# A change to a kernel

A Trainium2 kernel in Tile. Each change is traced through the code before it is run; then its result is given, and at the end why.

## The inputs

From the reference program:

~~~python
D_MODEL = 1024
BATCH = 1
SEQ = 512
DEPTH = 1
CHUNK = 64
N_META = 16
Q_BLOCK = 128
HEAD_DIM = 64
ROPE_DIM = HEAD_DIM // 4
ROPE_THETA = 500000.0
SB_HEADS = 8
DSA_HEADS = 8
KV_LATENT = 128
NOPE_DIM = HEAD_DIM - ROPE_DIM
IDX_HEADS = 8
IDX_DIM = 64
TOPK_MAX = 256
N_GROUPS = 4
EXP_PER_GROUP = 8
N_EXPERTS = N_GROUPS * EXP_PER_GROUP
TOP_E = 2
D_EXPERT = 512
EXPERT_BLOCK = 128
NORM_EPS = 1e-6
SB_W = SB_HEADS * HEAD_DIM
DSA_W = DSA_HEADS * HEAD_DIM
SPLITS = (SB_W, SB_W, SB_W, DSA_W, KV_LATENT, ROPE_DIM, IDX_HEADS * IDX_DIM, IDX_DIM, IDX_HEADS, D_MODEL, D_MODEL)
IN_WIDTH = 3 * SB_W + DSA_W + KV_LATENT + ROPE_DIM + IDX_HEADS * IDX_DIM + IDX_DIM + IDX_HEADS + 2 * D_MODEL
kernel_name = "hybrid_sb_dsa_hmoe_meta"
_drawn_inputs = setup_inputs
def setup_inputs(seed: int = 0) -> dict:
    key = jax.random.key(seed)
    ks = jax.random.split(key, 20)
    f32 = jnp.float32
    nrm = lambda k, shape, s: jax.random.normal(k, shape, f32) * s
    return {
        "x": nrm(ks[0], (BATCH, SEQ, D_MODEL), 1.0),
        "meta_tokens": nrm(ks[1], (N_META, D_MODEL), 1.0),
        "norm_mix_g": 1.0 + nrm(ks[2], (DEPTH, D_MODEL), 0.02),
        "w_in": nrm(ks[3], (DEPTH, D_MODEL, IN_WIDTH), D_MODEL ** -0.5),
        "w_uk": nrm(ks[4], (DEPTH, DSA_HEADS, KV_LATENT, NOPE_DIM), KV_LATENT ** -0.5),
        "w_uv": nrm(ks[5], (DEPTH, DSA_HEADS, KV_LATENT, HEAD_DIM), KV_LATENT ** -0.5),
        "w_up_a": nrm(ks[6], (DEPTH, SB_W, D_MODEL), SB_W ** -0.5),
        "w_up_b": nrm(ks[7], (DEPTH, DSA_W, D_MODEL), DSA_W ** -0.5),
        "w_o": nrm(ks[8], (DEPTH, D_MODEL, D_MODEL), D_MODEL ** -0.5),
        "norm_ffn_g": 1.0 + nrm(ks[9], (DEPTH, D_MODEL), 0.02),
        "w_group": nrm(ks[10], (DEPTH, D_MODEL, N_GROUPS), D_MODEL ** -0.5),
        "b_group": nrm(ks[11], (DEPTH, N_GROUPS), 0.01),
        "w_router": nrm(ks[12], (DEPTH, D_MODEL, N_EXPERTS), D_MODEL ** -0.5),
        "b_router": nrm(ks[13], (DEPTH, N_EXPERTS), 0.01),
        "w1": nrm(ks[14], (DEPTH, N_EXPERTS, D_MODEL, D_EXPERT), D_MODEL ** -0.5),
        "w3": nrm(ks[15], (DEPTH, N_EXPERTS, D_MODEL, D_EXPERT), D_MODEL ** -0.5),
        "w2": nrm(ks[16], (DEPTH, N_EXPERTS, D_EXPERT, D_MODEL), D_EXPERT ** -0.5),
        "norm_final_g": 1.0 + nrm(ks[17], (D_MODEL,), 0.02),
    }
def setup_inputs(seed=0):
    import zlib
    import numpy as np
    out = dict(_drawn_inputs(seed))
    spreads = {}
    factors = {'b_group': 3.206, 'b_router': 3.251, 'norm_final_g': 2.873}
    for name, (base, spread) in spreads.items():
        noise = np.random.default_rng([zlib.crc32(name.encode()), seed]).standard_normal(out[name].shape)
        drawn = base * np.exp(spread * noise) if base else spread * noise
        out[name] = __import__('jax').numpy.asarray(drawn.astype(out[name].dtype))
    for name, factor in factors.items():
        out[name] = (out[name] * factor).astype(out[name].dtype)
    return out
~~~

## The kernel

This version passes the check below. Parts that the changes do not touch are left out, as marked.

~~~python
from contextlib import ExitStack
import numpy as np
import concourse.bass as bass
import concourse.tile as tile
from concourse import mybir
from concourse._compat import with_exitstack
F32 = mybir.dt.float32
F32R = mybir.dt.float32r
F16 = mybir.dt.float16
BF16 = mybir.dt.bfloat16
I32 = mybir.dt.int32
U32 = mybir.dt.uint32
# ... lines 13 to 15 left out
D = 1024
T = 512
# ... lines 18 to 24 stand in the diff
EPS = 1e-6
NEG = -1e30
SLOT = 4224
CAP = 64
MAX_OV = 16
O_QA, O_KA, O_VA, O_QB, O_CKV, O_QI, O_KI, O_GA, O_GB = 0, 512, 1024, 1536, 2048, 2192, 2704, 2776, 3800
# ... lines 31 to 57 left out
def halves(n):
    return [(0, n)] if n <= 512 else [(0, n // 2), (n // 2, n)]
class Body:
    def __init__(self, ctx, tc, aps):
# ... lines 62 to 65 left out
        self.big = ent(tc.tile_pool(name="big", bufs=1))
        self.sm = ent(tc.tile_pool(name="sm", bufs=2))
        self.ps = ent(tc.tile_pool(name="ps", bufs=1, space=bass.MemoryType.PSUM))
        self.dr = ent(tc.tile_pool(name="dr", bufs=1, space=bass.MemoryType.DRAM))
# ... lines 70 to 74 left out
    def nm(self, s):
        self.n += 1
        return f"{s}{self.n}"
    def R(self, shape, dt=F32, s="r"):
# ... lines 79 to 87 stand in the diff
        return self.ps.tile([128, 512], F32, name=self.nm("tr"), tag="tr", bufs=2)
    def av(self):
        return self.ps.tile([128, 512], F32, name=self.nm("av"), tag="av", bufs=1)
    def S(self, shape, dt=F32, s="s", bufs=2, tag=None):
        return self.sm.tile(shape, dt, name=self.nm(s), tag=tag or s, bufs=bufs)
    def C(self, shape, dt=F32, s="c"):
        return self.cp.tile(shape, dt, name=self.nm(s), tag=self.nm(s), bufs=1)
    def queue(self, shape, *pieces):
        self.loads.append((shape, pieces))
# ... lines 97 to 104 left out
    def take(self):
        self.run_ahead(max(self.ahead, 1))
        t = self.issued[self.taken]
        self.issued[self.taken] = None
# ... lines 109 to 122 stand in the diff
            self.nc.scalar.activation(hi, src, AF.Copy)
            self.nc.vector.tensor_tensor(lo, src, hi.bitcast(F32), ALU.subtract)
        else:
            self.nc.scalar.activation(hi, src, AF.Copy, scale=scale)
            self.nc.vector.scalar_tensor_tensor(lo, src, scale, hi.bitcast(F32), op0=ALU.mult, op1=ALU.subtract)
    def setup(self):
# ... lines 129 to 137 left out
        self.srope = self.C([128, 128], F32R, "srope")
# ... lines 139 to 141 left out
        self.gat = [self.dr.tile([128, 8, 512], F32, name=f"gate{i}", tag=f"gate{i}") for i in range(2)]
        self.u2d = self.dr.tile([T, D], F32, name="u2d", tag="u2d")
        self.y2d = self.dr.tile([2 * T, D], F32, name="y2d", tag="y2d")
        win = a["w_in"].rearrange("(c p) n -> p c n", p=128)
        def unit(*cols):
            for kh in range(2):
                pc, at = [], 0
                for c0, n in cols:
                    pc.append((lambda t, at=at, n=n: t[:, :, at:at + n],
# ... lines 151 to 177 stand in the diff
                for kp in range(2):
                    self.queue([128, 2, 512], (lambda t: t, v[:, 2 * kp:2 * kp + 2, 512 * nh:512 * nh + 512]))
        v = a["w_o"].rearrange("(c p) n -> p c n", p=128)
        for nh in range(2):
# ... lines 182 to 190 left out
    def expert_pieces(self, w1, w3, w2):
# ... lines 192 to 197 left out
        for g in range(4):
            r.append(([128, 1, 1024], v[:, g:g + 1, :]))
# ... lines 200 to 206 stand in the diff
        nc.vector.tensor_scalar(ms[:rows], ss[:rows], 1.0 / D, EPS, op0=ALU.mult, op1=ALU.add)
# ... lines 208 to 210 left out
    def stage_u(self):
        nc, a = self.nc, self.a
# ... lines 213 to 226 stand in the diff
            x, rows = (xs[b], 128) if b < NB else (xm, NM)
# ... lines 228 to 230 left out
            if b < NB:
                for q in range(2):
# ... lines 233 to 235 left out
                    for i in range(2):
                        c0 = NM + 128 * b
                        self.pair_split(self.uH[2 * q + i][:, :, c0:c0 + 128], self.uL[2 * q + i][:, :, c0:c0 + 128],
                                        p[:, 256 * i:256 * i + 256].rearrange("p (c n) -> p c n", c=2))
            else:
                p = self.tr()
                for i in range(8):
                    nc.tensor.transpose(p[:, 16 * i:16 * i + 16], xn[:NM, 128 * i:128 * i + 128], self.idt[:NM, :NM])
# ... lines 244 to 251 stand in the diff
                nc.vector.tensor_copy(um[:, 2 * i:2 * i + 2].rearrange("p c (r m) -> p c r m", r=4)[:, :, :, 0:NM],
                                      u[i][:, :, 0:NM].bitcast(F32).unsqueeze(2).to_broadcast([128, 2, 4, NM]))
    def ust(self, c, b):
        if b < NB:
            cols = slice(NM + 128 * b, NM + 128 * b + 128)
            return self.uH[c // 2][:, c % 2, cols], self.uL[c // 2][:, c % 2, cols]
        return self.umH[:, c, :], self.umL[:, c, :]
    def proj_nat(self, blocks, n, evac):
        nc = self.nc
        w = [self.split(self.take(), n if n < 256 else None) for _ in range(2)]
        for i, b in enumerate(blocks):
# ... lines 263 to 265 left out
            for c in range(8):
                hi, lo = w[c // 4]
                sh, sl = self.ust(c, b)
# ... lines 269 to 292 stand in the diff
        v = [i[:, :n].rearrange(f"p ({' '.join(names)}) -> p {' '.join(names)}", **kw) for i in t]
        nc.gpsimd.tensor_tensor(v[0], x1, cos, ALU.mult)
        nc.gpsimd.tensor_tensor(v[1], x2, sin, ALU.mult)
# ... lines 296 to 299 left out
    def cossin(self, b0, nb):
        r = []
        for c in (C_COS, C_SIN):
            r.append(self.cs[:, c + 8 * b0:c + 8 * (b0 + nb)].rearrange("p (b f) -> p b f", b=nb))
# ... lines 304 to 318 stand in the diff
            kr, ki = c[:, :, 128:144], c[:, :, 144:208]
# ... lines 320 to 327 left out
        self.kr = self.R([128, NK], F32R, "kr")
        self.kiHL = self.R([128, 2, NK], F32R, "kiHL")
        self.ckv = self.R([128, 2, NK], F32R, "ckv")
        self.ckm = self.C([128, 2, 128], F32R, "ckm")
        for j in range(3):
# ... lines 333 to 338 left out
            for q, c0, n in ((p, NM, T), (pm, 0, NM)):
# ... lines 340 to 342 left out
                else:
                    t = self.kiHL if j == 1 else self.ckv
                    self.pair_split(t[:, 0, c0:c0 + n], t[:, 1, c0:c0 + n], q[:, :n])
            if j == 2:
# ... lines 347 to 353 stand in the diff
        for i in range(2):
            for bb in range(2):
                x = t[i][:, bb].rearrange("p (h f) -> p h f", h=8)
                cos, sin = self.cossin(2 * i + bb, 1)
                self.rope(x[:, :, 0:8], x[:, :, 8:16], x[:, :, 0:8], x[:, :, 8:16],
                          cos.to_broadcast([128, 8, 8]), sin.to_broadcast([128, 8, 8]), [128, 8, 8])
        return t
    def q_pair_from_nat(self, t, g, scale):
        p = self.tr()
        for b in range(4):
# ... lines 364 to 370 stand in the diff
            nc.scalar.activation(q[s, i], p[s], AF.Copy, scale=scale)
            nc.vector.scalar_tensor_tensor(q[d, i], p[s], scale, q[s, i].bitcast(F32), op0=ALU.mult, op1=ALU.subtract)
        return q
    def logits(self, q, i, j, hl, diag=False):
        nc = self.nc
        r = []
        nk = NM + 128 * (j + 1)
        for x0, x1 in halves(nk):
            p = self.mm()
            st = q[:, i, 128 * j:128 * j + 128]
            d = diag and x1 == nk
            nc.tensor.matmul(p[:, :x1 - x0], st, hl[:, 0, x0:x1], start=True, stop=False)
            nc.tensor.matmul(p[:, :x1 - x0], st, hl[:, 1, x0:x1], start=False, stop=not d)
            if d:
                nc.tensor.matmul(p[:, x1 - x0 - 128:x1 - x0], self.idb, self.maskb, start=False, stop=True)
            r.append((x0, x1, p[:, :x1 - x0]))
        return r
    OFF = [0, 144, 416, 816]
    def stage_scores(self):
        nc = self.nc
        self.sc = self.C([128, 1344], F32, "score")
        nat = self.nat_q()
        for g in range(4):
            q = self.q_pair_from_nat(nat, g, 1.0)
            for i in range(2):
# ... lines 396 to 402 stand in the diff
                        if h == 0:
                            nc.vector.tensor_scalar(o, r[:, :x1 - x0], w, 0.0, op0=ALU.mult, op1=ALU.add)
                        else:
                            nc.vector.scalar_tensor_tensor(o, r[:, :x1 - x0], w, o, op0=ALU.mult, op1=ALU.add)
        for j in range(4):
            o = self.OFF[j] + NM + 128 * j + 64
# ... lines 409 to 421 stand in the diff
        vm = self.R([128, 8, 128], F32R, "VM")
        self.nc.gpsimd.memset(vm.bitcast(F32), 0.0)
        return v, vm
    def v_put(self, v, vm, b, p, h0, nh):
# ... lines 426 to 428 left out
        else:
            for par in range(2):
                rows = slice(64 * par, 64 * par + 64)
                t = vm[rows, h0:h0 + nh, :].rearrange("p (g r) f -> p g r f", r=2)[:, :, par, :]
                s = src[rows].rearrange("p (g r) f -> p g r f", r=2)[:, :, par, :]
# ... lines 434 to 440 stand in the diff
                                  a[j][:, :, 0:NM].unsqueeze(2).to_broadcast([128, 2, 2, NM]))
# ... lines 442 to 452 stand in the diff
            nc.tensor.matmul(o, vm[:, h, :], mt, start=True, stop=False)
            for kt in range(4):
                n = 128 * (4 - kt)
                p = self.tr()
# ... lines 457 to 549 stand in the diff
        for b in range(5):
            p = self.mm()
# ... lines 552 to 554 left out
                s = [self.ckm[:, k, :] for k in range(2)]
# ... lines 556 to 637 stand in the diff
        for b in range(NB):
# ... lines 639 to 645 stand in the diff
        nc.scalar.dma_start(wr[:, :, 4:36], a["w_router"].rearrange("(p c) n -> p c n", p=128))
        br = self.C([128, 36], F32, "br")
        nc.scalar.dma_start(br[:, 0:4], a["b_group"].partition_broadcast(128))
        nc.scalar.dma_start(br[:, 4:36], a["b_router"].partition_broadcast(128))
        self.g2, self.wr, self.br = g2, wr, br
        for nh in range(2):
# ... lines 652 to 663 left out
    def route(self, b):
        nc, cs = self.nc, self.cs
        if b == 0:
# ... lines 667 to 671 left out
            nc.gpsimd.memset(self.onesb, 1.0)
# ... lines 673 to 683 stand in the diff
            for i in range(4):
                nc.tensor.transpose(p[:, 128 * i:128 * i + 128], uv[:, 4 * q + i, :], self.idt)
            (nc.scalar.copy if q else nc.vector.tensor_copy)(ut[q].rearrange("p c n -> p (c n)"), p)
# ... lines 687 to 693 stand in the diff
        lg = self.S([128, 36], F32, "lg")
        nc.vector.tensor_tensor(lg, lq[:, 0:36], self.br, ALU.add)
# ... lines 696 to 715 left out
        gi = softmax_top(lg[:, 0:4], 4, g8)
# ... lines 717 to 727 left out
        gt = self.S([128, 2], F32, "gt")
# ... lines 729 to 742 left out
    def slots(self):
        nc, cs = self.nc, self.cs
        cnt = self.av()[:, 0:32]
# ... lines 746 to 763 stand in the diff
        look(cs[:, C_PAR:C_PAR + 32], par)
        look(cs[:, C_COL:C_COL + 32], col)
# ... lines 766 to 796 left out
        nc.vector.tensor_tensor(self.tok, tp[:, 32:64], emp, ALU.add)
        self.dst = self.C([128, 32], I32, "dst")
# ... lines 799 to 806 stand in the diff
        nc.vector.tensor_tensor(o2, io, en[0:1].unsqueeze(1).to_broadcast(sh), ALU.is_lt)
        nc.vector.tensor_tensor(o1, o1, o2, ALU.mult)
# ... lines 809 to 811 left out
        nc.vector.tensor_reduce(oe, o1, axis=AX.X, op=ALU.add)
# ... lines 813 to 821 left out
    def x_pair(self, x):
        nc = self.nc
        xv = x.rearrange("t (p c) -> t c p", c=8)
        xs = []
        for q in range(2):
# ... lines 827 to 833 stand in the diff
            xs.append(t)
        return xs
    def up(self, xs, par, get):
        nc = self.nc
        p = self.mm()
        for g in range(4):
            hi, lo = self.split(get())
            for c in range(2):
# ... lines 842 to 855 stand in the diff
    def down(self, hid, get, ytile, yrows):
# ... lines 857 to 867 left out
        nc.scalar.activation(ytile[yrows, 0:512], o[0][0:64], AF.Copy)
# ... lines 869 to 875 stand in the diff
        for e in range(NE + 1):
            pr, par = divmod(e, 2)
            if e == 0:
# ... lines 879 to 885 stand in the diff
                g1 = self.up(xs[pr], par, self.take)
# ... lines 887 to 896 left out
        with self.tc.For_i(0, n, 1) as i:
# ... lines 898 to 903 left out
            xs = self.x_pair(x)
            w = [a[k][bass.ds(e, 1)].rearrange("o r f -> (o r) f") for k in ("w1", "w3", "w2")]
            pieces = iter(self.expert_pieces(*w))
            def get():
                shape, src = next(pieces)
# ... lines 909 to 922 stand in the diff
            h = self.h[b]
            for k in range(2):
                y = self.R([128, D], F32, "yin")
# ... lines 926 to 932 stand in the diff
def block_kernel(ctx: ExitStack, tc: tile.TileContext, **aps):
    s = Body(ctx, tc, aps)
    s.setup()
# ... lines 936 to 944 stand in the diff
    s.ahead = 20
# ... lines 946 to 971 left out
~~~

## The check

Each version is built for the chip and then run in the instruction-level simulator with its race detector on. The run must end, and the outputs must be finite and agree with the reference within bounds. A version can fail by a data race, a semaphore race, a deadlock, NaN or inf, wrong values, a read of memory that it has not written, or a refusal by the build. The simulator fills memory that was never written with NaN and refuses most reads of bytes that still belong to an earlier tile. Tile gives a tile its slot at its first write; tiles of one tag take their slots in the order in which the code first writes them, while other ready work may be reordered; a deadlock over slots is found when the kernel is built.

## Change 1, to the kernel above

~~~diff
--- before.py
+++ after.py
@@ -18,7 +18,7 @@
 NM = 16
 NK = T + NM
 NB = 4
-NH = 8
+NHEAD = 8
 HD = 64
 NE = 32
 DE = 512
@@ -79,9 +79,13 @@
         return self.big.tile(shape, dt, name=self.nm(s), tag="R", bufs=self.NR)
     def W(self, shape, dt=F32R, s="w"):
         return self.big.tile(shape, dt, name=self.nm(s), tag="W", bufs=self.NW)
-    def Tt(self, shape, dt=F32, s="t"):
-        return self.big.tile(shape, dt, name=self.nm(s), tag="T", bufs=self.NT)
-    NR, NW, NT = 26, 8, 10
+    def P(self, shape, dt=F32, s="p"):
+        return self.big.tile(shape, dt, name=self.nm(s), tag="P", bufs=self.NP)
+    def A(self, shape, dt=F32, s="a"):
+        return self.big.tile(shape, dt, name=self.nm(s), tag="A", bufs=self.NA)
+    def H(self, shape, dt=F32, s="h"):
+        return self.big.tile(shape, dt, name=self.nm(s), tag="H", bufs=self.NH)
+    NR, NW, NP, NA, NH = 27, 8, 4, 4, 6
     def mm(self):
         return self.ps.tile([128, 512], F32, name=self.nm("mm"), tag="mm", bufs=5)
     def tr(self):
@@ -109,14 +113,14 @@
         self.taken += 1
         self.run_ahead()
         return t
-    def split(self, raw, n=None):
+    def split(self, raw, n=None, eng=None):
         shape = [128] + list(raw.shape[1:])
         hi, lo = self.W(shape), self.W(shape)
         r, h, l = raw, hi, lo
         if n is not None:
             r, h, l = raw[:, :, :n], hi[:, :, :n], lo[:, :, :n]
         self.nc.scalar.activation(h, r, AF.Copy)
-        self.nc.vector.tensor_tensor(l, r, h.bitcast(F32), ALU.subtract)
+        (eng or self.nc.vector).tensor_tensor(l, r, h.bitcast(F32), ALU.subtract)
         return hi, lo
     def pair_split(self, hi, lo, src, scale=None):
         if scale is None:
@@ -151,27 +155,26 @@
                                win[:, 4 * kh:4 * kh + 4, c0:c0 + n]))
                     at += n
                 self.queue([128, 4, 256], *pc)
+        def unit128(c0):
+            self.queue([128, 8, 128], (lambda t: t, win[:, :, c0:c0 + 128]))
         unit((O_CKV, 144), (O_KI, 72))
         unit((O_QI, 256))
         unit((O_QI + 256, 256))
         unit((O_VA, 256))
         unit((O_VA + 256, 256))
-        gates = [O_GA + 256 * i for i in range(4)] + [O_GB + 256 * i for i in range(4)]
-        self.gate_units = 0
-        order = []
-        for g2 in range(2):
-            order += [("a", g2), ("g",), ("g",)]
-        order += [("b", 0), ("b", 1), ("g",), ("g",), ("g",), ("g",)]
-        gi = 0
-        for o in order:
-            if o[0] == "a":
-                unit((O_QA + 256 * o[1], 256))
-                unit((O_KA + 256 * o[1], 256))
-            elif o[0] == "b":
-                unit((O_QB + 256 * o[1], 256))
+        self.gate_n = 0
+        for g in range(4):
+            if g == 0:
+                unit128(O_QA)
+                unit128(O_KA)
+            if g < 3:
+                unit128(O_QA + 128 * (g + 1))
+                unit128(O_KA + 128 * (g + 1))
             else:
-                unit((gates[gi], 256))
-                gi += 1
+                unit((O_QB, 256))
+                unit((O_QB + 256, 256))
+            for i in range(4 * g, 4 * g + 4):
+                unit128((O_GA if i < 8 else O_GB) + 128 * (i % 8))
         for w in ("w_up_a", "w_up_b"):
             v = a[w].rearrange("(c p) n -> p c n", p=128)
             for nh in range(2):
@@ -200,7 +203,7 @@
         return r
     def rstd(self, x, rows=128):
         nc = self.nc
-        junk = self.Tt([128, D], F32, "junk")
+        junk = self.A([128, D], F32, "junk")
         ss = self.S([128, 1], F32, "ss")
         nc.scalar.activation(junk[:rows], x, AF.Square, accum_out=ss[:rows])
         ms = self.S([128, 1], F32, "ms")
@@ -213,14 +216,14 @@
         self.uH = [self.R([128, 2, NK], F32R, "uH") for _ in range(4)]
         self.uL = [self.R([128, 2, NK], F32R, "uL") for _ in range(4)]
         xs = []
-        xm = self.Tt([128, D], F32, "xm")
+        xm = self.P([128, D], F32, "xm")
         nc.scalar.dma_start(xm[:NM], a["meta_tokens"])
         for b in range(NB):
-            t = self.Tt([128, D], F32, "x")
+            t = self.R([128, D], F32, "x")
             nc.sync.dma_start(t, a["x"][128 * b:128 * b + 128])
             xs.append(t)
             if b == 0:
-                gb = self.Tt([128, D], F32, "gmix")
+                gb = self.P([128, D], F32, "gmix")
                 nc.scalar.dma_start(gb, a["norm_mix_g"].partition_broadcast(128))
             self.run_ahead(1 if b == 1 else 0)
         for b in range(NB + 1):
@@ -244,8 +247,8 @@
                 for i in range(4):
                     self.pair_split(self.uH[i][:, :, 0:NM], self.uL[i][:, :, 0:NM],
                                     p[:, 32 * i:32 * i + 32].rearrange("p (c n) -> p c n", c=2))
-        self.umH = self.Tt([128, 8, 128], F32R, "umH")
-        self.umL = self.Tt([128, 8, 128], F32R, "umL")
+        self.umH = self.R([128, 8, 128], F32R, "umH")
+        self.umL = self.R([128, 8, 128], F32R, "umL")
         for um, u in ((self.umH, self.uH), (self.umL, self.uL)):
             nc.vector.memset(um.bitcast(F32), 0.0)
             for i in range(4):
@@ -269,24 +272,20 @@
                 for k, (s, m) in enumerate(((sh, hi), (sh, lo), (sl, hi))):
                     nc.tensor.matmul(o, s, m[:, c % 4, :n], start=(c == 0 and k == 0), stop=(c == 7 and k == 2))
             evac(b, o)
-    def proj_t(self, evac, keys=False):
-        nc = self.nc
-        w = [self.split(self.take()) for _ in range(2)]
-        cols = [(0, 264), (264, 528)] if keys else [(NM, NK)]
-        for j in range(2):
-            for x0, x1 in cols:
-                p = self.mm()
-                for c in range(8):
-                    hi, lo = w[c // 4]
-                    wh = hi[:, c % 4, 128 * j:128 * j + 128]
-                    wl = lo[:, c % 4, 128 * j:128 * j + 128]
-                    uh, ul = self.uH[c // 2][:, c % 2, x0:x1], self.uL[c // 2][:, c % 2, x0:x1]
-                    for k, (s, m) in enumerate(((wh, uh), (wh, ul), (wl, uh))):
-                        nc.tensor.matmul(p[:, :x1 - x0], s, m, start=(c == 0 and k == 0), stop=(c == 7 and k == 2))
-                evac(j, x0, x1, p[:, :x1 - x0])
+    def proj_t(self, evac, keys=False, eng=None):
+        nc = self.nc
+        hi, lo = self.split(self.take(), eng=eng)
+        for x0, x1 in [(0, 264), (264, 528)] if keys else [(NM, NK)]:
+            p = self.mm()
+            for c in range(8):
+                uh, ul = self.uH[c // 2][:, c % 2, x0:x1], self.uL[c // 2][:, c % 2, x0:x1]
+                for k, (s, m) in enumerate(((hi, uh), (hi, ul), (lo, uh))):
+                    nc.tensor.matmul(p[:, :x1 - x0], s[:, c, :], m, start=(c == 0 and k == 0), stop=(c == 7 and k == 2))
+            evac(x0, x1, p[:, :x1 - x0])
     def rope(self, o1, o2, x1, x2, cos, sin, shape):
         nc = self.nc
-        t = [self.S([128, 4 * 64], F32, "rp", bufs=4) for _ in range(4)]
+        tt = self.H([128, 4, 64], F32, "rp")
+        t = [tt[:, i, :] for i in range(4)]
         n = int(np.prod(shape[1:]))
         names = "abc"[:len(shape) - 1]
         kw = {k: v for k, v in zip(names, shape[1:])}
@@ -304,15 +303,15 @@
         return r
     def stage_c(self):
         nc = self.nc
-        cn = self.Tt([128, 4, 216], F32, "cn")
-        cm = self.Tt([128, 1, 216], F32, "cm")
+        cn = self.P([128, 4, 216], F32, "cn")
+        cm = self.H([128, 1, 216], F32, "cm")
         self.wi = self.C([128, 4, 8], F32, "wi")
         def evac(b, p):
             nc.scalar.activation(cn[:, b, :] if b < NB else cm[:, 0, :], p, AF.Copy)
         self.proj_nat(list(range(5)), 216, evac)
         nc.vector.tensor_copy(self.wi, cn[:, :, 208:216])
-        xt = self.Tt([128, 4, 2, 128], F32, "xt")
-        xtm = self.Tt([128, 1, 2, 128], F32, "xtm")
+        xt = self.P([128, 4, 2, 128], F32, "xt")
+        xtm = self.H([128, 1, 2, 128], F32, "xtm")
         for c, x, b0, nb in ((cn, xt, 0, 4), (cm, xtm, 4, 1)):
             nc.gpsimd.memset(x[:, :, 0, :], 0.0)
             cos, sin = self.cossin(b0, nb)
@@ -347,7 +346,7 @@
                 self.pair_split(self.ckm[:, 0, :], self.ckm[:, 1, :], pm[:, 0:128])
     def nat_q(self):
         nc = self.nc
-        t = [self.Tt([128, 2, 512], F32, "nat") for _ in range(2)]
+        t = [self.P([128, 2, 512], F32, "nat") for _ in range(2)]
         for u in range(2):
             self.proj_nat(list(range(4)), 256, lambda b, p: nc.scalar.activation(
                 t[b // 2][:, b % 2, 256 * u:256 * u + 256], p, AF.Copy))
@@ -364,7 +363,7 @@
             self.nc.tensor.transpose(p[:, 128 * b:128 * b + 128], t[b // 2][:, b % 2, 128 * g:128 * g + 128], self.idt)
         return self.q_pair(p, scale)
     def q_pair(self, p, scale):
-        q = self.Tt([128, 2, 512], F32R, "Q")
+        q = self.P([128, 2, 512], F32R, "Q")
         self.pair_split(q[0:64, 0], q[64:128, 0], p[0:64], scale) if False else None
         nc = self.nc
         for i, (s, d) in enumerate(((slice(0, 64), slice(64, 128)), (slice(64, 128), slice(0, 64)))):
@@ -396,7 +395,7 @@
                 h = 2 * g + i
                 for j in range(4):
                     for x0, x1, p in self.logits(q, i, j, self.kiHL):
-                        r = self.Tt([128, 400], F32, "relu")
+                        r = self.H([128, 400], F32, "relu")
                         nc.scalar.activation(r[:, :x1 - x0], p, AF.Relu)
                         o = self.sc[:, self.OFF[j] + x0:self.OFF[j] + x1]
                         w = self.wi[:, j, h:h + 1]
@@ -409,13 +408,22 @@
             nc.gpsimd.memset(self.sc[0:64, o:o + 64], -3.0e38)
     def stage_topk(self, j):
         nc = self.nc
-        nk = NM + 128 * (j + 1)
+        nk = self.WID[j]
         w = self.sc[:, self.OFF[j]:self.OFF[j] + nk]
-        for r in range(16):
-            m8 = self.S([128, 8], F32, "m8")
-            nc.vector.max(m8, w)
-            nc.vector.match_replace(w, m8, w, -3.4e38)
-        nc.vector.tensor_scalar(w, w, -3.2e38, NEG, op0=ALU.is_gt, op1=ALU.mult)
+        if j == 0:
+            nc.vector.tensor_scalar(w, w, -1.0, None, op0=ALU.mult)
+            back = w[:, ::-1]
+            for r in range((nk - 128) // 8):
+                m8 = self.S([128, 8], F32, "m8")
+                nc.vector.max(m8, back)
+                nc.vector.match_replace(back, m8, back, -3.4e38)
+            nc.vector.tensor_scalar(w, w, -3.2e38, NEG, op0=ALU.is_lt, op1=ALU.mult)
+        else:
+            for r in range(16):
+                m8 = self.S([128, 8], F32, "m8")
+                nc.vector.max(m8, w)
+                nc.vector.match_replace(w, m8, w, -3.4e38)
+            nc.vector.tensor_scalar(w, w, -3.2e38, NEG, op0=ALU.is_gt, op1=ALU.mult)
         nc.gpsimd.memset(w[0:64, nk - 64:nk], NEG)
     def v_tiles(self):
         v = [self.R([128, 8, 128], F32R, "V") for _ in range(4)]
@@ -434,7 +442,7 @@
                 self.pair_split(t[:, :, 0:64], t[:, :, 64:128], s)
     def attend(self, a, v, vm, g, ym, yout):
         nc = self.nc
-        am = self.Tt([128, 4, 128], F32, "am")
+        am = self.H([128, 4, 128], F32, "am")
         nc.gpsimd.memset(am, 0.0)
         for j in range(4):
             nc.gpsimd.tensor_copy(am[:, j].rearrange("p (i r m) -> p i r m", i=2, r=2)[:, :, :, 0:NM],
@@ -442,11 +450,11 @@
         pm = self.tr()
         for j in range(4):
             nc.tensor.transpose(pm[:, 128 * j:128 * j + 128], am[:, j], self.idt)
-        mt = self.Tt([128, 512], F32R, "mt")
+        mt = self.H([128, 512], F32R, "mt")
         nc.scalar.activation(mt, pm, AF.Copy)
         for r in (32, 96):
             nc.vector.tensor_tensor(mt[r:r + 32], pm[r:r + 32], mt[r:r + 32].bitcast(F32), ALU.subtract)
-        yf = self.Tt([128, 512], F32, "yf")
+        yf = self.H([128, 512], F32, "yf")
         for i in range(2):
             h = 2 * g + i
             o = self.av()
@@ -457,93 +465,86 @@
                 for j in range(kt, 4):
                     nc.tensor.transpose(p[:, 128 * (j - kt):128 * (j - kt) + 128],
                                         a[j][:, i, NM + 128 * kt:NM + 128 * kt + 128], self.idt)
-                t = self.Tt([128, 2, 512], F32R, "aT")
+                t = self.A([128, 2, 512], F32R, "aT")
                 self.pair_split(t[:, 0, :n], t[:, 1, :n], p[:, :n])
                 for s in range(2):
                     nc.tensor.matmul(o[:, 128 * kt:], v[kt][:, h, :], t[:, s, :n],
                                      start=False, stop=(kt == 3 and s == 1))
             top, bot = (slice(0, 64), slice(64, 128)) if i == 0 else (slice(64, 128), slice(0, 64))
-            tmp = self.Tt([128, 512], F32, "yt")
+            tmp = self.H([128, 512], F32, "yt")
             nc.scalar.activation(tmp[top], o[bot], AF.Copy)
             nc.vector.tensor_tensor(yf[top], o[top], tmp[top], ALU.add)
         y = self.R([128, 2, 512], F32R, ym)
         self.pair_split(y[:, 0], y[:, 1], yf)
         yout.append(y)
     def gate_unit(self):
-        u = self.gate_units
-        self.gate_units += 1
-        nc = self.nc
-        def evac(j, x0, x1, p):
-            s = self.Tt([128, 512], F32, "gst")
+        u = self.gate_n
+        self.gate_n += 1
+        nc = self.nc
+        def evac(x0, x1, p):
+            s = self.H([128, 512], F32, "gst")
             nc.scalar.activation(s, p, AF.Copy)
-            nc.scalar.dma_start(self.gat[u // 4][:, 2 * (u % 4) + j, :], s)
-        self.proj_t(evac)
-    def stage_a(self):
-        nc = self.nc
+            nc.scalar.dma_start(self.gat[u // 8][:, u % 8, :], s)
+        self.proj_t(evac, eng=nc.gpsimd)
+    def a_values(self):
         v, vm = self.v_tiles()
         for u in range(2):
             self.proj_nat(list(range(5)), 256, lambda b, p: self.v_put(v, vm, b, p, 4 * u, 4))
+        self.va = v, vm
         self.ya = []
-        for g2 in range(2):
-            qs, ks = [], []
-            self.proj_t(lambda j, x0, x1, p: qs.append(self.q_pair(p, 0.125)))
-            hl = {}
-            def evk(j, x0, x1, p):
-                if x0 == 0:
-                    hl[j] = [self.R([128, 2, NK], F32R, "HL") for _ in range(2)]
-                for i in range(2):
-                    s = slice(64 * i, 64 * i + 64)
-                    for d in (s, slice(64 - 64 * i, 128 - 64 * i)):
-                        nc.scalar.activation(hl[j][i][d, 0, x0:x1], p[s], AF.Copy)
-                    for d in (s, slice(64 - 64 * i, 128 - 64 * i)):
-                        nc.vector.tensor_tensor(hl[j][i][d, 1, x0:x1], p[s], hl[j][i][s, 0, x0:x1].bitcast(F32), ALU.subtract)
-            self.proj_t(evk, keys=True)
-            for gg in range(2):
-                self.a_pair(2 * g2 + gg, qs[gg], hl[gg], v, vm)
-                self.stage_topk(3 - (2 * g2 + gg))
-                self.gate_unit()
-    def a_pair(self, g, q, hl, v, vm):
+    def a_qk(self):
+        nc = self.nc
+        qs = []
+        self.proj_t(lambda x0, x1, p: qs.append(self.q_pair(p, 0.125)))
+        hl = [self.R([128, 2, NK], F32R, "HL") for _ in range(2)]
+        def evk(x0, x1, p):
+            for i in range(2):
+                s = slice(64 * i, 64 * i + 64)
+                for d in (s, slice(64 - 64 * i, 128 - 64 * i)):
+                    nc.scalar.activation(hl[i][d, 0, x0:x1], p[s], AF.Copy)
+                for d in (s, slice(64 - 64 * i, 128 - 64 * i)):
+                    nc.vector.tensor_tensor(hl[i][d, 1, x0:x1], p[s], hl[i][s, 0, x0:x1].bitcast(F32), ALU.subtract)
+        self.proj_t(evk, keys=True)
+        return qs[0], hl
+    WID = [NM + 128 * (j + 1) for j in range(4)]
+    PLACE = {3: (0, 0), 2: (1, 0), 1: (2, 0), 0: (2, 544)}
+    LEN = [1056, 800, 832]
+    def view(self, t, j):
+        k, o = self.PLACE[j]
+        return t[k][:, o:o + 2 * self.WID[j]].rearrange("p (i n) -> p i n", i=2)
+    def a_weights(self, q, hl):
         nc = self.nc
         tl = [self.R([128, 1056], F32, "Z") for _ in range(3)]
         te = [self.R([128, 1056], F32, "E") for _ in range(3)]
-        wid = [NM + 128 * (j + 1) for j in range(4)]
-        place = {3: (0, 0), 2: (1, 0), 1: (2, 0), 0: (2, 544)}
-        def view(t, j):
-            k, o = place[j]
-            return t[k][:, o:o + 2 * wid[j]].rearrange("p (i n) -> p i n", i=2)
+        n = self.LEN
         for j in (3, 2, 1, 0):
             for i in range(2):
                 for x0, x1, p in self.logits(q, i, j, hl[i], diag=True):
-                    nc.scalar.activation(view(tl, j)[:, i, x0:x1], p, AF.Copy)
-                    nc.scalar.activation(view(te, j)[:, i, x0:x1], p, AF.Abs)
-        n = [1056, 800, 832]
+                    nc.scalar.activation(self.view(tl, j)[:, i, x0:x1], p, AF.Copy)
+            k = self.PLACE[j][0]
+            if j != 1:
+                nc.gpsimd.tensor_scalar(te[k][:, :n[k]], tl[k][:, :n[k]], 40.0, None, op0=ALU.min)
         for k in range(3):
-            nc.scalar.activation(te[k][:, :n[k]], te[k][:, :n[k]], AF.Exp, scale=-1.0)
+            nc.scalar.activation(te[k][:, :n[k]], te[k][:, :n[k]], AF.Exp)
         for k in range(3):
             nc.scalar.activation(te[k][:, :n[k]], te[k][:, :n[k]], AF.Ln, bias=1.0)
-        for k in range(3):
-            z, e = tl[k][:, :n[k]], te[k][:, :n[k]]
-            nc.vector.scalar_tensor_tensor(e, z, 0.0, e, op0=ALU.max, op1=ALU.add)
         for j in (3, 2, 1, 0):
+            k = self.PLACE[j][0]
+            if j != 0:
+                z, e = tl[k][:, :n[k]], te[k][:, :n[k]]
+                nc.vector.tensor_tensor(e, z, e, ALU.max)
             for i in range(2):
-                e = view(te, j)[:, i, ::-1]
+                e = self.view(te, j)[:, i, ::-1]
                 nc.vector.tensor_tensor_scan(e, e, e, 0.0, ALU.add, ALU.max)
-        for k in range(3):
-            z, e = tl[k][:, :n[k]], te[k][:, :n[k]]
-            nc.gpsimd.tensor_tensor(z, z, e, ALU.subtract)
-            nc.scalar.activation(z, z, AF.Exp)
-        self.attend([view(tl, j) for j in range(4)], v, vm, g, "ya", self.ya)
-    def stage_b(self):
+            if j != 1:
+                z, e = tl[k][:, :n[k]], te[k][:, :n[k]]
+                nc.gpsimd.tensor_tensor(z, z, e, ALU.subtract)
+                nc.scalar.activation(z, z, AF.Exp)
+        return [self.view(tl, j) for j in range(4)]
+    def b_values(self):
         nc, a = self.nc, self.a
-        nat = self.nat_q()
-        uk = self.Tt([128, 8, 128], F32, "uk")
-        nc.gpsimd.memset(uk, 0.0)
-        for r in range(2):
-            nc.sync.dma_start(uk[:, :, 64 * r + 16:64 * r + 64], a["w_uk"].rearrange("h c n -> c h n"))
-        ukH, ukL = self.R([128, 8, 128], F32R, "ukH"), self.R([128, 8, 128], F32R, "ukL")
-        self.pair_split(ukH, ukL, uk)
-        uv = self.Tt([128, 8, 64], F32, "uv")
-        nc.sync.dma_start(uv, a["w_uv"].rearrange("h c d -> c h d"))
+        uv = self.A([128, 8, 64], F32, "uv")
+        nc.scalar.dma_start(uv, a["w_uv"].rearrange("h c d -> c h d"))
         uvr = self.R([128, 2, 512], F32R, "uvr")
         self.pair_split(uvr[:, 0], uvr[:, 1], uv.rearrange("p h d -> p (h d)"))
         v, vm = self.v_tiles()
@@ -556,82 +557,85 @@
             for k, (x, y) in enumerate(((0, 0), (0, 1), (1, 0))):
                 nc.tensor.matmul(p, s[x], uvr[:, y], start=(k == 0), stop=(k == 2))
             self.v_put(v, vm, b, p, 0, 8)
+        self.vb = v, vm
         self.yb = []
-        for g in range(4):
-            q = self.q_pair_from_nat(nat, g, 0.125)
-            hls = []
-            for i in range(2):
-                h = 2 * g + i
-                hl = self.R([128, 2, NK], F32R, "HL")
-                for x0, x1 in halves(NK):
-                    p = self.mm()[:, :x1 - x0]
-                    nc.tensor.matmul(p, ukH[:, h], self.ckv[:, 0, x0:x1], start=True, stop=False)
-                    nc.tensor.matmul(p, ukH[:, h], self.ckv[:, 1, x0:x1], start=False, stop=False)
-                    nc.tensor.matmul(p, ukL[:, h], self.ckv[:, 0, x0:x1], start=False, stop=False)
-                    nc.tensor.matmul(p, self.srope, self.kr[:, x0:x1], start=False, stop=True)
-                    self.pair_split(hl[:, 0, x0:x1], hl[:, 1, x0:x1], p)
-                hls.append(hl)
-            tl = [self.R([128, 1056], F32, "L") for _ in range(3)]
-            wid = [NM + 128 * (j + 1) for j in range(4)]
-            place = {3: (0, 0), 2: (1, 0), 1: (2, 0), 0: (2, 544)}
-            def view(j):
-                k, o = place[j]
-                return tl[k][:, o:o + 2 * wid[j]].rearrange("p (i n) -> p i n", i=2)
-            for i in range(2):
-                mx = self.S([128, 8], F32, "mx")
-                for j in (3, 2, 1, 0):
-                    for k, (x0, x1, p) in enumerate(self.logits(q, i, j, hls[i])):
-                        bias = self.sc[:, self.OFF[j] + x0:self.OFF[j] + x1]
-                        c = j if k == 0 else 4
-                        nc.vector.tensor_tensor_reduce(view(j)[:, i, x0:x1], p, bias, 1.0, -3.0e38, ALU.add, ALU.max, mx[:, c:c + 1])
-                nc.vector.tensor_tensor(mx[:, 3:4], mx[:, 3:4], mx[:, 4:5], ALU.max)
-                nm = self.S([128, 4], F32, "nmx")
-                nc.vector.tensor_scalar(nm, mx[:, 0:4], -1.0, None, op0=ALU.mult)
-                sm_ = self.S([128, 4], F32, "smx")
-                for j in (3, 2, 1, 0):
-                    w = view(j)[:, i]
-                    nc.scalar.activation(w, w, AF.Exp, bias=nm[:, j:j + 1], accum_out=sm_[:, j:j + 1])
-                rc = self.S([128, 4], F32, "rcx")
-                nc.vector.reciprocal(rc, sm_)
-                for j in (3, 2, 1, 0):
-                    w = view(j)[:, i]
-                    nc.vector.tensor_scalar(w, w, rc[:, j:j + 1], None, op0=ALU.mult)
-            self.attend([view(j) for j in range(4)], v, vm, g, "yb", self.yb)
-            self.gate_unit()
-    def stage_mix(self):
+    def b_keys(self):
         nc, a = self.nc, self.a
-        ups = []
-        self.zH, self.zL = [], []
-        ta = []
-        for br, y in ((0, self.ya), (1, self.yb)):
-            gt = []
-            for q in range(4):
-                t = self.R([128, 2, 512], F32, "gate")
-                nc.sync.dma_start(t, self.gat[br][:, 2 * q:2 * q + 2, :])
-                gt.append(t)
-            for t in gt:
-                nc.scalar.activation(t, t, AF.Sigmoid)
-            for nh in range(2):
-                w = [self.split(self.take()) for _ in range(2)]
-                for d in range(4):
-                    dd = 4 * nh + d
-                    p = self.mm()
-                    for c in range(4):
-                        hi, lo = w[c // 2]
-                        wh, wl = hi[:, c % 2, 128 * d:128 * d + 128], lo[:, c % 2, 128 * d:128 * d + 128]
-                        for k, (s, m) in enumerate(((wh, 0), (wh, 1), (wl, 0))):
-                            nc.tensor.matmul(p, s, y[c][:, m, :], start=(c == 0 and k == 0), stop=(c == 3 and k == 2))
-                    g = gt[dd // 2][:, dd % 2, :]
-                    nc.vector.tensor_tensor(g, p, g, ALU.mult)
-                    if br == 1:
-                        o = ta[dd // 2][:, dd % 2, :]
-                        nc.gpsimd.tensor_tensor(o, o, g, ALU.add)
-                        if dd % 2 == 0:
-                            self.zH.append(self.R([128, 2, 512], F32R, "zH"))
-                            self.zL.append(self.R([128, 2, 512], F32R, "zL"))
-                        self.pair_split(self.zH[dd // 2][:, dd % 2, :], self.zL[dd // 2][:, dd % 2, :], o)
-            if br == 0:
-                ta = gt
+        uk = self.A([128, 8, 128], F32, "uk")
+        nc.gpsimd.memset(uk, 0.0)
+        for r in range(2):
+            nc.scalar.dma_start(uk[:, :, 64 * r + 16:64 * r + 64], a["w_uk"].rearrange("h c n -> c h n"))
+        self.uk = self.R([128, 8, 128], F32R, "ukH"), self.R([128, 8, 128], F32R, "ukL")
+        self.pair_split(self.uk[0], self.uk[1], uk)
+    def b_weights(self, nat, g):
+        nc = self.nc
+        ukH, ukL = self.uk
+        q = self.q_pair_from_nat(nat, g, 0.125)
+        hls = []
+        for i in range(2):
+            h = 2 * g + i
+            hl = self.R([128, 2, NK], F32R, "HL")
+            for x0, x1 in halves(NK):
+                p = self.mm()[:, :x1 - x0]
+                nc.tensor.matmul(p, ukH[:, h], self.ckv[:, 0, x0:x1], start=True, stop=False)
+                nc.tensor.matmul(p, ukH[:, h], self.ckv[:, 1, x0:x1], start=False, stop=False)
+                nc.tensor.matmul(p, ukL[:, h], self.ckv[:, 0, x0:x1], start=False, stop=False)
+                nc.tensor.matmul(p, self.srope, self.kr[:, x0:x1], start=False, stop=True)
+                self.pair_split(hl[:, 0, x0:x1], hl[:, 1, x0:x1], p)
+            hls.append(hl)
+        tl = [self.R([128, 1056], F32, "L") for _ in range(3)]
+        for i in range(2):
+            mx = self.S([128, 8], F32, "mx")
+            for j in (3, 2, 1, 0):
+                for k, (x0, x1, p) in enumerate(self.logits(q, i, j, hls[i])):
+                    bias = self.sc[:, self.OFF[j] + x0:self.OFF[j] + x1]
+                    c = j if k == 0 else 4
+                    nc.vector.tensor_tensor_reduce(self.view(tl, j)[:, i, x0:x1], p, bias, 1.0, -3.0e38, ALU.add, ALU.max, mx[:, c:c + 1])
+            nc.vector.tensor_tensor(mx[:, 3:4], mx[:, 3:4], mx[:, 4:5], ALU.max)
+            nm = self.S([128, 4], F32, "nmx")
+            nc.vector.tensor_scalar(nm, mx[:, 0:4], -1.0, None, op0=ALU.mult)
+            sm_ = self.S([128, 4], F32, "smx")
+            for j in (3, 2, 1, 0):
+                w = self.view(tl, j)[:, i]
+                nc.scalar.activation(w, w, AF.Exp, bias=nm[:, j:j + 1], accum_out=sm_[:, j:j + 1])
+            rc = self.S([128, 4], F32, "rcx")
+            nc.vector.reciprocal(rc, sm_)
+            for j in (3, 2, 1, 0):
+                w = self.view(tl, j)[:, i]
+                nc.vector.tensor_scalar(w, w, rc[:, j:j + 1], None, op0=ALU.mult)
+        return [self.view(tl, j) for j in range(4)]
+    def gate_load(self, br):
+        gt = []
+        for q in range(4):
+            t = self.R([128, 2, 512], F32, "gate")
+            self.nc.scalar.dma_start(t, self.gat[br][:, 2 * q:2 * q + 2, :])
+            gt.append(t)
+        for t in gt:
+            self.nc.scalar.activation(t, t, AF.Sigmoid)
+        return gt
+    def up_half(self, br, nh):
+        nc = self.nc
+        if br == 1 and nh == 0:
+            self.zH, self.zL = [], []
+        y = self.yb if br else self.ya
+        w = [self.split(self.take()) for _ in range(2)]
+        for d in range(4):
+            dd = 4 * nh + d
+            p = self.mm()
+            for c in range(4):
+                hi, lo = w[c // 2]
+                wh, wl = hi[:, c % 2, 128 * d:128 * d + 128], lo[:, c % 2, 128 * d:128 * d + 128]
+                for k, (s, m) in enumerate(((wh, 0), (wh, 1), (wl, 0))):
+                    nc.tensor.matmul(p, s, y[c][:, m, :], start=(c == 0 and k == 0), stop=(c == 3 and k == 2))
+            g = self.gt[br][dd // 2][:, dd % 2, :]
+            nc.vector.tensor_tensor(g, p, g, ALU.mult)
+            if br == 1:
+                o = self.gt[0][dd // 2][:, dd % 2, :]
+                nc.gpsimd.tensor_tensor(o, o, g, ALU.add)
+                if dd % 2 == 0:
+                    self.zH.append(self.R([128, 2, 512], F32R, "zH"))
+                    self.zL.append(self.R([128, 2, 512], F32R, "zL"))
+                self.pair_split(self.zH[dd // 2][:, dd % 2, :], self.zL[dd // 2][:, dd % 2, :], o)
     def stage_o(self):
         nc, a = self.nc, self.a
         self.h = []
@@ -639,7 +643,7 @@
             t = self.R([128, D], F32, "h")
             nc.sync.dma_start(t, a["x"][128 * b:128 * b + 128])
             self.h.append(t)
-        g2 = self.Tt([128, D], F32, "gffn")
+        g2 = self.P([128, D], F32, "gffn")
         nc.scalar.dma_start(g2, a["norm_ffn_g"].partition_broadcast(128))
         wr = self.R([128, 8, 36], F32, "wr")
         nc.scalar.dma_start(wr[:, :, 0:4], a["w_group"].rearrange("(p c) n -> p c n", p=128))
@@ -673,11 +677,11 @@
             self.trib = self.C([128, 128], BF16, "trib")
             nc.vector.tensor_copy(self.trib, cs[:, C_TRI:C_TRI + 128])
         rs = self.rstd(self.h[b])
-        u2 = self.Tt([128, D], F32, "u2")
+        u2 = self.P([128, D], F32, "u2")
         nc.vector.scalar_tensor_tensor(u2, self.h[b], rs[:, 0:1], self.g2, op0=ALU.mult, op1=ALU.mult)
         nc.gpsimd.dma_start(self.u2d[128 * b:128 * b + 128, :], u2)
         lp = self.tr()
-        ut = [self.Tt([128, 4, 128], F32, "u2t") for _ in range(2)]
+        ut = [self.A([128, 4, 128], F32, "u2t") for _ in range(2)]
         uv = u2.rearrange("t (p c) -> t c p", c=8)
         for q in range(2):
             p = self.tr()
@@ -687,7 +691,7 @@
         lp = self.av()
         for c in range(8):
             nc.tensor.matmul(lp[:36, 0:128], self.wr[:, c, :], ut[c // 4][:, c % 4, :], start=(c == 0), stop=(c == 7))
-        lt = self.S([36, 128], F32, "lt")
+        lt = self.H([36, 128], F32, "lt")
         nc.vector.tensor_copy(lt, lp[:36, 0:128])
         lq = self.av()
         nc.tensor.transpose(lq[:, 0:36], lt, self.idt[:36, :36])
@@ -746,18 +750,18 @@
         for b in range(NB):
             nc.tensor.matmul(cnt, self.onesb, self.os[:, b, :], start=(b == 0), stop=(b == NB - 1))
         thr = cs[:, C_THR:C_THR + 7]
-        cn = self.S([128, 32], F32, "cnt")
+        cn = self.S([128, 32], F32, "cnt", bufs=1)
         nc.vector.tensor_copy(cn, cnt)
-        gt = self.S([128, 32, 7], F32, "cgt", bufs=1)
+        gt = self.H([128, 32, 7], F32, "cgt")
         nc.vector.tensor_tensor(gt, cn.unsqueeze(2).to_broadcast([128, 32, 7]), thr.unsqueeze(1).to_broadcast([128, 32, 7]), ALU.is_gt)
-        ex = self.S([128, 32], F32, "extra")
+        ex = self.S([128, 32], F32, "extra", bufs=1)
         nc.vector.tensor_reduce(ex, gt, axis=AX.X, op=ALU.add)
-        en = self.S([128, 32], F32, "exend")
+        en = self.S([128, 32], F32, "exend", bufs=1)
         nc.vector.tensor_tensor_scan(en, ex, ex, 0.0, ALU.add, ALU.max)
-        st = self.S([128, 32], F32, "exst")
+        st = self.S([128, 32], F32, "exst", bufs=1)
         nc.vector.tensor_tensor(st, en, ex, ALU.subtract)
         def look(tbl, out):
-            t = self.S([128, 8, 32], F32, "look", bufs=1)
+            t = self.H([128, 8, 32], F32, "look")
             nc.vector.tensor_tensor(t, self.eh.rearrange("p b k e -> p (b k) e"), tbl.unsqueeze(1).to_broadcast([128, 8, 32]), ALU.mult)
             nc.vector.tensor_reduce(out, t, axis=AX.X, op=ALU.add)
         par, col, base = (self.S([128, 8], F32, f"lk{i}") for i in range(3))
@@ -799,8 +803,8 @@
         nc.vector.scalar_tensor_tensor(self.dst, tp[:, 0:32], -1.0, emp, op0=ALU.add, op1=ALU.add)
         self.nov = self.C([1, 1], I32, "nov")
         nc.vector.tensor_copy(self.nov, en[0:1, 31:32])
-        o1 = self.Tt([1, MAX_OV, 32], F32, "ovo1")
-        o2 = self.Tt([1, MAX_OV, 32], F32, "ovo2")
+        o1 = self.H([1, MAX_OV, 32], F32, "ovo1")
+        o2 = self.H([1, MAX_OV, 32], F32, "ovo2")
         io = cs[0:1, C_I128:C_I128 + MAX_OV].unsqueeze(2).to_broadcast([1, MAX_OV, 32])
         sh = [1, MAX_OV, 32]
         nc.vector.tensor_tensor(o1, io, st[0:1].unsqueeze(1).to_broadcast(sh), ALU.is_ge)
@@ -827,7 +831,7 @@
             p = self.tr()
             for i in range(4):
                 nc.tensor.transpose(p[:, 128 * i:128 * i + 128], xv[:, 4 * q + i, :], self.idt)
-            t = self.Tt([128, 4, 2, 2, 64], F32R, "xs")
+            t = self.A([128, 4, 2, 2, 64], F32R, "xs")
             src = p.rearrange("p (c r n) -> p c r n", c=4, r=2)
             for r in range(2):
                 self.pair_split(t[:, :, r, 0, :], t[:, :, r, 1, :], src[:, :, r, :])
@@ -842,14 +846,14 @@
                 st = xs[(2 * g + c) // 4][:, (2 * g + c) % 4, par].rearrange("p s n -> p (s n)")
                 nc.tensor.matmul(p, st, hi[:, c, :], start=(g == 0 and c == 0), stop=False)
                 nc.tensor.matmul(p, st, lo[:, c, :], start=False, stop=(g == 3 and c == 1))
-        tmp = self.Tt([64, 512], F32, "etmp")
+        tmp = self.H([64, 512], F32, "etmp")
         nc.scalar.activation(tmp, p[64:128], AF.Copy)
         nc.vector.tensor_tensor(tmp, p[0:64], tmp, ALU.add)
         return tmp
     def hidden(self, g1, g3):
         nc = self.nc
         nc.scalar.activation(g1, g1, AF.Silu)
-        hid = self.Tt([64, 4, 128], F32, "hid")
+        hid = self.H([64, 4, 128], F32, "hid")
         nc.vector.tensor_tensor(hid.rearrange("t c p -> t p c"), g1.rearrange("t (p c) -> t p c", c=4),
                                 g3.rearrange("t (p c) -> t p c", c=4), ALU.mult)
         return hid
@@ -869,7 +873,7 @@
         nc.vector.tensor_copy(ytile[yrows, 512:1024], o[1][0:64])
     def stage_moe(self):
         nc = self.nc
-        X = [self.Tt([128, D], F32, "X") for _ in range(2)]
+        X = [self.P([128, D], F32, "X") for _ in range(2)]
         for x in X:
             nc.gpsimd.memset(x, 0.0)
         xs, ys, hid = {}, {}, {}
@@ -879,7 +883,7 @@
                 self.gather(X[0], 128, self.tok[:, 0:1])
             if e < NE and par == 0:
                 xs[pr] = self.x_pair(X[pr % 2])
-                ys[pr] = self.Tt([128, D], F32, "Y")
+                ys[pr] = self.P([128, D], F32, "Y")
                 if pr + 1 < NE // 2:
                     self.gather(X[(pr + 1) % 2], 128, self.tok[:, pr + 1:pr + 2])
             if e < NE:
@@ -909,14 +913,14 @@
                 t = self.R(shape, F32, "raw")
                 nc.sync.dma_start(t, src)
                 return t
-            y = self.Tt([128, D], F32, "Y")
+            y = self.P([128, D], F32, "Y")
             nc.gpsimd.memset(y[64:128], 0.0)
             g1 = self.up(xs, 0, get)
             self.down(self.hidden(g1, self.up(xs, 0, get)), get, y, slice(0, 64))
             self.scatter(y, ti[:, 1:2])
     def stage_out(self):
         nc, a = self.nc, self.a
-        gf = self.Tt([128, D], F32, "gfin")
+        gf = self.A([128, D], F32, "gfin")
         nc.scalar.dma_start(gf, a["norm_final_g"].partition_broadcast(128))
         yv = self.y2d.rearrange("(t k) d -> t k d", k=2)
         for b in range(NB):
@@ -926,7 +930,7 @@
                 nc.sync.dma_start(y, yv[128 * b:128 * b + 128, k, :])
                 nc.vector.scalar_tensor_tensor(h, y, self.gates[:, b, k:k + 1], h, op0=ALU.mult, op1=ALU.add)
             rs = self.rstd(h)
-            o = self.Tt([128, D], F32, "out")
+            o = self.A([128, D], F32, "out")
             nc.vector.scalar_tensor_tensor(o, h, rs[:, 0:1], gf, op0=ALU.mult, op1=ALU.mult)
             nc.sync.dma_start(a["out"][128 * b:128 * b + 128, :], o)
 @with_exitstack
@@ -936,9 +940,33 @@
     s.stage_u()
     s.stage_c()
     s.stage_scores()
-    s.stage_a()
-    s.stage_b()
-    s.stage_mix()
+    s.a_values()
+    aw = s.a_weights(*s.a_qk())
+    for g in range(4):
+        if g < 3:
+            nxt = s.a_weights(*s.a_qk())
+        else:
+            nat = s.nat_q()
+            s.b_keys()
+            nxt = s.b_weights(nat, 0)
+        s.attend(aw, *s.va, g, "ya", s.ya)
+        for j in ((3,), (2,), (1, 0), ())[g]:
+            s.stage_topk(j)
+        for _ in range(4):
+            s.gate_unit()
+        aw = nxt
+    s.b_values()
+    s.gt = [s.gate_load(0)]
+    for g in range(4):
+        if g < 3:
+            nxt = s.b_weights(nat, g + 1)
+        s.attend(aw, *s.vb, g, "yb", s.yb)
+        if g in (1, 2):
+            s.up_half(0, g - 1)
+        aw = nxt
+    s.gt.append(s.gate_load(1))
+    s.up_half(1, 0)
+    s.up_half(1, 1)
     s.ahead = 14
     s.stage_o()
     s.slots()
~~~

### Trace

1. Hunks in order.
- `NH` becomes `NHEAD`; tag `T` (10 slots) becomes `P` (4), `A` (4), `H` (6); `NR` goes from 26 to 27.
- `split` and `proj_t` take `eng`; `unit128` queues `[128, 8, 128]` weights, in a new order.
- `x`, `umH`, `umL` move to `R`; `rp` becomes one `H` tile of `[128, 4, 64]`.
- `stage_topk(0)` removes the 16 smallest through a reversed view.
- `a_weights` replaces Abs/Exp/Ln by min/Exp/Ln/max; stages a, b and mix are interleaved.
- `lt`, `cgt`, `look`, `ovo` and the expert temporaries change tags; some `S` tiles go to one buffer.

2. Space. `T` was 10 × 4096 = 40960 bytes. Now P 16384, A 16384 and H 6 × 2048 (largest `am`, `yf`, `ovo1`) total 45056; R adds 4224. Growth is 8320. Removed from `sm`: `rp` 4096, `cgt` 896, `look` 1024, `lt` 1024, four halved tags 512, which is 7552. Net growth is 768 bytes. R 114048 + W 32768 + 45056 = 191872. The constants are partly left out, so the total cannot be formed; the growth is small.

3. Does the load order match the takes? Queue after VA: QA0, KA0, QA1, KA1, gates 0-3; QA2, KA2, gates 4-7; QA3, KA3, gates 8-11; QB twice, gates 12-15; then `w_up_a`, `w_up_b`. Code: `a_values` takes VA; `a_qk` takes QA0, KA0; trip g=0 takes QA1, KA1, then four `gate_unit`; trip g=2 takes QA3, KA3; g=3 takes QB in `nat_q`, then four gates. `up_half(0,0)`, `(0,1)`, `(1,0)`, `(1,1)` follow. Every trip agrees, and `hi[:, c, :]` on eight chunks of 128 columns fits `unit128`.

4. Gates: u=0..15 write `self.gat[u // 8][:, u % 8, :]`; u=8 is the first O_GB unit, so row and branch agree. `gate_load(0)` comes after u=7 was written, and `gate_load(1)` after u=15. Tile orders DRAM tile reads after those writes.

5. Softplus. `max(z, ln(1+exp(min(z,40))))` equals softplus to fp32: at 40 the log is 40, and above it z wins. exp(40) is 2.4e17, finite. Masked z near -1e30 gives exp 0, ln 1 = 0, max 0; later exp(z-e) is 0.
Tile 2 holds j=1 at 0:544 and j=0 at 544:832. The min runs at j=3, 2, 0, so after both views are written. The max for tile 2 runs at j=1 over all 832 before either scan, and the final exp at j=0 after both scans. No column is read unwritten. `nc.gpsimd.tensor_scalar` has only SBUF operands, and so has the gate `split` on GpSimd; the Trainium skill's PSUM page bars that engine only from PSUM.

6. Top-k for j=0. 144 columns, (144-128)/8 = 2 rounds drop 16. Rows 0:64 hold -3.0e38 in the last 64 columns; negated they are +3.0e38 and drop first, and the last memset masks all 64 anyway. Ties at zero: choosing the best keeps low indices, so removing must take high indices first; `w[:, ::-1]` does that. Marked -3.4e38 with `is_lt -3.2e38` gives NEG to removed ones. The polarity is right. All four j finish by trip g=2, before the first `b_weights` in g=3 reads `self.sc`.

7. Can tag R deadlock? First the passing count: uH/uL 8, kr, ckv, V 4, VM = 15; with two ya, four HL, three Z, three E it is 27 against 26. This resolves: logits for j=1 and j=0 need four of the five `mm` tiles, so the matmuls can finish, two HL are released, and E2 gets its slot.

8. New count, g=2: 15 + ya 2 + old Z 3 = 20; HL 2 gives 22; Z0, E0, Z1, E1 give 26; Z2 gives 27. E2 is first written after the last logits, when HL is free. A raw tile loaded ahead (the starting `ahead` is left out) delays Z2, but the four last logits still fit `mm`. Moreover `attend(aw)` depends on none of these tiles: its reads of the old Z use tr, av, H and A, and its own R tile `y` is written only at the end. So old Z can be released by other ready work.

9. g=3: uH/uL 8, kr, ckv, V and VM 5, ya 3, Z 3, uk 2 = 23; HL 2 gives 25; L0 and L1 give 27. L2 needs a 28th slot. Is that a cycle? L2 waits for a release; the old Z is released by attend's transposes, which need only `am` (H), `mt` (H), `aT` (A), tr and av. None waits for L2 or for blocked `mm` tiles. `y` follows L2 in R order, after Z is free. No cycle.

10. Branch b: kr, ckv, ya 4, uk 2, V 5, L 3, gates 4 = 20. In g=2 with two yb it is 22, plus HL 2 and L 3 = 27; attend again can free old L. `up_half(0,1)` then ends ya. The mix has gates 8, yb 4 and at most eight z tiles, which fits.

11. Tag P: `nat` 2 plus `Q` up to 2; earlier `xm`, `gb`; later X 2 plus Y 2. Tag A: `xs` two per pair, two pairs, 4 slots; `aT` rotates; `uk` and `uv` end at their split. Tag H: `am`, `mt`, `yf`, `yt` stay within 6. In experts, two `etmp` and `hid` per trip; the retained `hid` makes four. The hidden lines of `down` and of the overflow loop are not judged.

12. `rp` width: the printed call uses `[128, 8, 8]`, n = 64, exactly the new width. `stage_c`'s calls are left out; eight pairs by four blocks would be 32.

13. Names: `self.va`, `self.vb`, `self.uk`, `self.gt`, `self.ya`, `self.yb` are set before their first readers; `self.NH` is the class attribute, and `view` receives the list. PSUM tags stay 5+2+1 = 8 banks, `mm` [128, 512] one bank each.

14. Weighing. No fault follows from the printed lines. The riskiest new access is the first write of L2 in g=3, where R is full; it is closed by `attend` reading aw through `nc.tensor.transpose(p[...], a[j][:, i, ...], self.idt)` with no R tile before `y`. What remains is a slot deadlock through left-out lines or a space overrun. The forecast is a pass.

Verdict before the run: it passes the check (chance of passing: 73 in 100).

### Result

The version passed the check.

## Why change 1 passed

A near version deadlocked:

~~~text
DeadlockException: Deadlock detected!
Tile junk26_106 (needed by I-108, InstActivation from kernel.py::208) is waiting for a slot of tag 'A' of pool 'big' (bufs=4); all of that tag's slots are held by x20_93, x22_97, x24_102, x25_104.
If the tiles on a line above must be live at the same time, raise bufs= for their tag or give some of them another tag.
  line 996, in kernel: with tile.TileContext(nc) as tc:
~~~

From that version to this one:

~~~diff
--- before.py
+++ after.py
@@ -220,5 +220,5 @@
         nc.scalar.dma_start(xm[:NM], a["meta_tokens"])
         for b in range(NB):
-            t = self.A([128, D], F32, "x")
+            t = self.R([128, D], F32, "x")
             nc.sync.dma_start(t, a["x"][128 * b:128 * b + 128])
             xs.append(t)
~~~

The near version broke in `stage_u`. Its first loop loads four `x` tiles before the second loop normalizes any of them. `rstd` then needs a fresh tile: `junk = self.A([128, D], F32, "junk")`, written by `nc.scalar.activation(junk[:rows], x, AF.Square, accum_out=ss[:rows])`.

In the near version `x` was also `self.A`, and `A` has 4 slots. The message shows `junk26_106` waiting while `x20_93`, `x22_97`, `x24_102`, `x25_104` hold all four. The blocked Square itself reads an `x`, and each other `x` still awaits its own `rstd`, so none can be released. No order helps.

The line `t = self.R([128, D], F32, "x")` prevents this. The four `x` sit among 27 `R` slots; with `uH`/`uL` 8 and `umH`/`umL` 2 that is 14, before any raw weights, whose starting number is left out. `A` is free for `junk`. In the kernel before the change, `x` and `junk` shared `T` with 10 slots, of which `xm`, `gb` and four `x` took 6.

The deciding rule, that a tile waits until a slot of its tag is released, comes from the message together with the code.

On a chip. No chip run of this version is shown, and a pass in the simulator leaves that open.

The trace in hindsight. The forecast was right. Steps 7 to 10 decided it: they count `R` through the interleaved attention and find that `attend` can release the old tiles. The pass shows that the build finds no deadlock over those slots, without proving each count, and it settles the space doubt of step 2.

The place where the near version broke was not tested: step 1 notes that `x` moves to `R`, but step 11 lists tag `A` as `xs`, `aT`, `uk` and `uv`, omitting `junk` beside four live `x`.

Step 12's `stage_c` widths, step 8's raw tiles loaded ahead and step 11's `down` and overflow loop rested on left-out lines.

To carry over. When one tile tag is split into smaller ones, list for each new tag the tiles that a loop holds together, and add any helper's scratch tile that must be written before the first of them can be released.
